# A change to a kernel

A Trainium2 kernel in Tile for eight cores. Each change is traced through the code before it is run; then its result is given, and at the end why.

## The inputs

From the reference program:

~~~python
D_MODEL = 1024
BATCH = 1
SEQ = 1024
DEPTH = 1
POOL_WINDOWS = (2, 4, 8, 16)
POOL_GROUPS = len(POOL_WINDOWS)
POOL_GROUP_DIM = D_MODEL // 8
POOL_WIDTH = POOL_GROUPS * POOL_GROUP_DIM
DN_HEAD_DIM = 128
DN_HEADS = D_MODEL // 128
DN_WIDTH = DN_HEADS * DN_HEAD_DIM
CONV_WIDTH = 4
CHUNK = 64
FFN_HIDDEN = ((8 * D_MODEL // 3) + 127) // 128 * 128
N_SUBLAYERS = 3
RMS_EPS = 1e-6
L2_EPS = 1e-6
MIX_IN_SIZES = (POOL_WIDTH, DN_WIDTH, DN_WIDTH, DN_WIDTH, DN_WIDTH, DN_HEADS, DN_HEADS, D_MODEL, D_MODEL)
MIX_IN_WIDTH = int(sum(MIX_IN_SIZES))
MIX_IN_SPLITS = tuple(int(s) for s in np.cumsum(MIX_IN_SIZES)[:-1])
kernel_name = "hybrid_pool_deltanet_macaron_adaln"
_drawn_inputs = setup_float32
def setup_float32(seed: int = 0) -> dict:
    key = jax.random.key(0)
    ks = jax.random.split(key, 20)
    D, L, F = D_MODEL, DEPTH, FFN_HIDDEN
    def nrm(k, shape, fan_in):
        return jax.random.normal(k, shape, jnp.float32) * fan_in ** -0.5
    x = jax.random.normal(ks[0], (BATCH, SEQ, D), jnp.float32)
    c = jax.random.normal(ks[1], (BATCH, D), jnp.float32)
    ada_w = 0.5 * nrm(ks[2], (L, D, N_SUBLAYERS * 3 * D), D)
    ada_b = 0.01 * jax.random.normal(ks[3], (L, N_SUBLAYERS * 3 * D), jnp.float32)
    norm_g = 1.0 + 0.05 * jax.random.normal(ks[4], (L, N_SUBLAYERS, D), jnp.float32)
    ffn1_w_in = nrm(ks[5], (L, D, 2 * F), D)
    ffn1_w_out = nrm(ks[6], (L, F, D), F)
    ffn2_w_in = nrm(ks[7], (L, D, 2 * F), D)
    ffn2_w_out = nrm(ks[8], (L, F, D), F)
    mix_w_in = nrm(ks[9], (L, D, MIX_IN_WIDTH), D)
    conv_w = nrm(ks[10], (L, CONV_WIDTH, 3 * DN_WIDTH), CONV_WIDTH)
    a_log = jnp.log(jax.random.uniform(ks[11], (L, DN_HEADS), jnp.float32, minval=1.0, maxval=16.0))
    dt = jnp.exp(jax.random.uniform(ks[12], (L, DN_HEADS), jnp.float32,
                                    minval=math.log(1e-3), maxval=math.log(1e-1)))
    dt_bias = dt + jnp.log(-jnp.expm1(-dt))
    dn_norm_g = 1.0 + 0.05 * jax.random.normal(ks[13], (L, DN_HEAD_DIM), jnp.float32)
    pool_w = nrm(ks[14], (L, POOL_GROUPS, POOL_GROUP_DIM, POOL_GROUP_DIM), POOL_GROUP_DIM)
    pool_scale = 1.0 + 0.1 * jax.random.normal(ks[15], (L, POOL_WIDTH), jnp.float32)
    pool_proj = nrm(ks[16], (L, POOL_WIDTH, D), POOL_WIDTH)
    dn_proj = nrm(ks[17], (L, DN_WIDTH, D), DN_WIDTH)
    mix_w_out = nrm(ks[18], (L, D, D), D)
    final_g = 1.0 + 0.05 * jax.random.normal(ks[19], (D,), jnp.float32)
    return {"x": x, "c": c, "ada_w": ada_w, "ada_b": ada_b, "norm_g": norm_g,
            "ffn1_w_in": ffn1_w_in, "ffn1_w_out": ffn1_w_out,
            "ffn2_w_in": ffn2_w_in, "ffn2_w_out": ffn2_w_out,
            "mix_w_in": mix_w_in, "conv_w": conv_w, "a_log": a_log, "dt_bias": dt_bias,
            "dn_norm_g": dn_norm_g, "pool_w": pool_w, "pool_scale": pool_scale,
            "pool_proj": pool_proj, "dn_proj": dn_proj, "mix_w_out": mix_w_out,
            "final_g": final_g}
def setup_float32(seed=0):
    import zlib
    import numpy as np
    out = dict(_drawn_inputs(seed))
    spreads = {}
    factors = {'ada_b': 6.341, 'norm_g': 3.496, 'dn_norm_g': 8.0, 'pool_scale': 3.628}
    for name, (base, spread) in spreads.items():
        noise = np.random.default_rng([zlib.crc32(name.encode()), seed]).standard_normal(out[name].shape)
        drawn = base * np.exp(spread * noise) if base else spread * noise
        out[name] = __import__('jax').numpy.asarray(drawn.astype(out[name].dtype))
    for name, factor in factors.items():
        out[name] = (out[name] * factor).astype(out[name].dtype)
    return out
def setup_inputs():
    return {k: jnp.asarray(v).astype(jnp.bfloat16) for k, v in setup_float32(0).items()}
~~~

## The kernel

This version passes the check below.

~~~python
import numpy as np
import ml_dtypes
from concourse import mybir
import concourse.bass as bass
AF = mybir.ActivationFunctionType
ALU = mybir.AluOpType
BF = mybir.dt.bfloat16
F32 = mybir.dt.float32
AX = mybir.AxisListType
G8 = [list(range(8))]
ALLC = ("core_a", "core_b", "hbm")
T = 1024
D = 1024
TB = 256
NB = T // TB
NT = TB // 128
HS = 352
MT = [(0, 128), (128, 128), (256, 96)]
EPS = 1e-6
def input_shard_spec():
    return {
        "x": (None, None, ALLC),
        "c": (None, ALLC),
        "ada_w": (None, ALLC, None),
        "ffn1_w_out": (None, ALLC, None),
        "ffn2_w_out": (None, ALLC, None),
        "a_log": (None, ALLC),
        "dt_bias": (None, ALLC),
        "pool_proj": (None, None, ALLC),
        "dn_proj": (None, None, ALLC),
        "mix_w_out": (None, None, ALLC),
    }
def _const_bf():
    p = np.arange(128)
    ident = np.eye(128, dtype=np.float32)
    cols = [ident]
    j = p[:, None]
    i = p[None, :]
    for l in range(7):
        m = ((j >> (l + 1)) == (i >> (l + 1))) & (((j >> l) & 1) == 0) & (((i >> l) & 1) == 1)
        cols.append(m.astype(np.float32))
    return np.concatenate(cols, axis=1).astype(ml_dtypes.bfloat16)
def _const_f32():
    p = np.arange(128)
    ident = np.eye(128, dtype=np.float32)
    upper = (p[:, None] <= p[None, :]).astype(np.float32)
    neg = np.where(p[:, None] <= p[None, :], 0.0, -1e30).astype(np.float32)
    return np.concatenate([ident, upper, neg], axis=1)
def _core_table():
    rows = []
    for r in range(8):
        w = 2 ** (1 + r // 2)
        onehot = [1.0 if s == r else 0.0 for s in range(8)]
        cont = [1.0 if w >= 4 else 0.0, 1.0 if w >= 8 else 0.0, 1.0 if w >= 16 else 0.0]
        corr = [w / min(t + 1, w) for t in range(16)]
        rows.append(onehot + cont + [1.0 / w] + corr + [0.0] * 4)
    return np.array(rows, dtype=np.float32)
def kernel(tc, ins, outs):
    nc = tc.nc
    out = outs[0]
    mm = nc.tensor.matmul
    from contextlib import ExitStack
    with ExitStack() as es:
        P1 = es.enter_context(tc.tile_pool(name="const", bufs=1))
        PB = es.enter_context(tc.tile_pool(name="blk", bufs=1))
        PW = es.enter_context(tc.tile_pool(name="work", bufs=2))
        es0 = ExitStack()
        PX = es.enter_context(tc.tile_pool(name="xch", bufs=2))
        P0 = es0.enter_context(tc.tile_pool(name="start", bufs=1))
        PF = es.enter_context(tc.tile_pool(name="pffn", bufs=2, space=bass.MemoryType.PSUM))
        PP = es.enter_context(tc.tile_pool(name="pmix", bufs=2, space=bass.MemoryType.PSUM))
        PS = es.enter_context(tc.tile_pool(name="psml", bufs=2, space=bass.MemoryType.PSUM))
        def ffb():
            return PF.tile([128, 2, 256], F32, name="ffb")
        def ffw():
            return PF.tile([128, 512], F32, name="ffw", tag="ffb")
        def big():
            return PP.tile([128, 512], F32, name="big")
        par = [0]
        def sml():
            return PS.tile([128, 512], F32, name="sml", tag="sml%d" % par[0])
        def smlb():
            return PS.tile([128, 1024], BF, name="smlb", tag="sml%d" % par[0])
        cbf_d = nc.inline_tensor(_const_bf(), name="cbf_d")
        cf_d = nc.inline_tensor(_const_f32(), name="cf_d")
        ct_d = nc.inline_tensor(_core_table(), name="ct_d")
        pid = nc.sync.partition_id()
        MW = TB + 2 * NT
        rows = P0.tile([128, 128], BF, name="rows")
        rows2 = P0.tile([32, 128], BF, name="rows2")
        c1 = P0.tile([1, 128], BF, name="c1")
        idt = P1.tile([128, 128], BF, name="idt")
        cbf = P1.tile([128, 7 * 128], BF, name="cbf")
        cf = P1.tile([128, 3 * 128], F32, name="cf")
        ctab = P1.tile([128, 32], F32, name="ctab")
        adaw = [P0.tile([128, n], BF, name="adaw%d" % i) for i, n in enumerate((2048, 4096))]
        xo = P0.tile([128, 8, 128], BF, name="xo")
        xm = P1.tile([128, NB, MW], BF, name="xm")
        w1i = P1.tile([128, 8, 2, HS], BF, name="w1i")
        w1o = P1.tile([128, 3, 1024], BF, name="w1o", tag="wo")
        w2i = [None]
        w2o = [None]
        wm = P1.tile([128, 8, 834], BF, name="wm")
        dnp = P1.tile([128, 8, 128], BF, name="dnp")
        mxo = P1.tile([128, 8, 128], BF, name="mxo")
        ppj = P0.tile([128, 4, 128], BF, name="ppj")
        plw = P0.tile([128, 4, 128], BF, name="plw")
        fgo = P1.tile([128, 128], BF, name="fgo")
        hsc = P0.tile([128, 2], BF, name="hsc")
        SYNC = mybir.DependencyInfo(mybir.DependencyClass.Sync, mybir.DependencyReason.DATA)
        hist = []
        PACE = 3
        sq_ = nc.sync.dma_start
        aq_ = nc.scalar.dma_start
        def ld(out, in_, **kw):
            d = nc.sync.dma_start(out=out, in_=in_, **kw)
            if len(hist) >= PACE:
                tc.add_manual_dep(d.ins, hist[-PACE].ins.name, SYNC, reason="paced load")
            hist.append(d)
        sq_(out=xo[:], in_=ins["x"][0].rearrange("(p t) n -> p t n", p=128))
        aq_(out=c1[:], in_=ins["c"][:, :])
        d_ada0 = aq_(out=adaw[0][:], in_=ins["ada_w"][0][:, 0:2048])
        sq_(out=idt[:], in_=cbf_d[:, 0:128])
        aq_(out=rows[0:72, :], in_=ins["ada_b"][0].rearrange("(a b) -> a b", b=128))
        aq_(out=rows[72:96, :], in_=ins["norm_g"][0].rearrange("s (a b) -> (s a) b", b=128))
        wv = ins["ffn1_w_in"][0].rearrange("(k p) n -> p k n", p=128)
        sq_(out=w1i[:, :, 0, :], in_=wv[:, :, bass.ds(pid * HS, HS)])
        d_w11 = sq_(out=w1i[:, :, 1, :], in_=wv[:, :, bass.ds(pid * HS + 2816, HS)])
        tc.add_manual_dep(d_w11.ins, d_ada0.ins.name, SYNC, reason="paced load")
        def load_wo(dst, src):
            ld(dst[:, 0:2, :], src[0:256, :].rearrange("(m p) n -> p m n", p=128))
            ld(dst[0:96, 2, :], src[256:352, :])
        def loads():
            load_wo(w1o, ins["ffn1_w_out"][0])
            ld(ctab[:], ct_d[bass.ds(pid, 1), :].partition_broadcast(128))
            ld(adaw[1][:, 0:2048], ins["ada_w"][0][:, 2048:4096])
            ld(adaw[1][:, 2048:4096], ins["ada_w"][0][:, 4096:6144])
            for pt in range(3):
                ld(rows2[pt * 4:pt * 4 + 4, :], ins["conv_w"][0][:, bass.ds(pid * 128 + pt * 1024, 128)])
            ld(rows2[12:13, :], ins["dn_norm_g"][:, :])
            ld(rows2[13:17, :], ins["pool_scale"][0].rearrange("(a b) -> a b", b=128))
            mwv = ins["mix_w_in"][0].rearrange("(k p) n -> p k n", p=128)
            ld(wm[:, :, 768:832], mwv[:, :, bass.ds(pid * 64, 64)])
            ld(wm[:, :, 832:833], mwv[:, :, bass.ds(pid + 4608, 1)], allow_slow_non_contiguous=True)
            ld(wm[:, :, 833:834], mwv[:, :, bass.ds(pid + 4616, 1)], allow_slow_non_contiguous=True)
            for q, off in ((1, 1536), (0, 512), (2, 2560), (3, 3584), (4, 4624), (5, 5648)):
                ld(wm[:, :, q * 128:(q + 1) * 128], mwv[:, :, bass.ds(pid * 128 + off, 128)])
            ld(hsc[:, 0:1], ins["a_log"][0:1, 0:1].partition_broadcast(128))
            ld(hsc[:, 1:2], ins["dt_bias"][0:1, 0:1].partition_broadcast(128))
            ld(cf[:], cf_d[:, :])
            ld(cbf[:], cbf_d[:, 128:1024])
            ld(plw[:], ins["pool_w"][0].rearrange("g c d -> c g d"))
            ld(ppj[:], ins["pool_proj"][0].rearrange("(g d) n -> d g n", d=128))
            ld(dnp[:], ins["dn_proj"][0].rearrange("(k p) n -> p k n", p=128))
            ld(mxo[:], ins["mix_w_out"][0].rearrange("(k p) n -> p k n", p=128))
            ld(fgo[:], ins["final_g"][bass.ds(pid * 128, 128)].unsqueeze(0).partition_broadcast(128))
        ident = idt[:]
        def lmask(l):
            return cbf[:, 128 * l:128 * (l + 1)]
        identf = cf[:, 0:128]
        upperf = cf[:, 128:256]
        negm = cf[:, 256:384]
        onesb = P1.tile([128, 128], BF, name="onesb")
        nc.gpsimd.memset(onesb[:], 1.0)
        nhalf = P1.tile([128, 8], F32, name="nhalf")
        nc.gpsimd.memset(nhalf[:], -0.5)
        onerow = P1.tile([128, TB], BF, name="onerow")
        nc.gpsimd.memset(onerow[:], 1.0)
        S = P1.tile([128, 128], BF, name="S")
        nc.gpsimd.memset(S[:], 0.0)
        qkvr = P1.tile([128, 3, T + 4], BF, name="qkvr")
        nc.gpsimd.memset(qkvr[:, :, 0:4], 0.0)
        xpT = P1.tile([66, T + 16], F32, name="xpT")
        nc.gpsimd.memset(xpT[:, 0:16], 0.0)
        def rsq(dst, src):
            nc.gpsimd.tensor_tensor(dst, src, nhalf[:, 0:src.shape[-1]], ALU.pow)
        strm = [None]
        def exchange(dst, src, kind, pat, st=None):
            with tc.collective(replica_groups=G8, shared_outs=[dst], sems=1, stream=strm[0]) as cc:
                (recv,) = cc.sems
                inc = cc.remote_dma_broadcast_einops(dst, src, remote_sem=recv, **{kind: pat})
                cc.wait_inc(recv, inc, acquire=[dst])
                return cc.last_trigger
        evc = [0]
        def evac(dst, src):
            evc[0] += 1
            if evc[0] % 2:
                nc.vector.tensor_copy(dst, src)
            else:
                nc.scalar.activation(dst, src, AF.Copy)
        def silu2(dst, psrc, th):
            nc.scalar.activation(th, psrc, AF.Tanh, scale=0.5)
            nc.vector.scalar_tensor_tensor(dst, th, 1.0, psrc, ALU.add, ALU.mult)
        def send_x(msg, pq, tag):
            sqo = PW.tile([128, TB], BF, name="sqo")
            nc.vector.tensor_tensor(sqo[:], msg[:, 0:TB], msg[:, 0:TB], ALU.mult)
            for tt in range(NT):
                mm(pq[:, tt:tt + 1], lhsT=sqo[:, tt * 128:(tt + 1) * 128], rhs=onesb[:, 0:1], start=True, stop=True)
            nc.vector.tensor_copy(msg[:, TB:MW].bitcast(F32), pq[:, 0:NT])
            xa = (pl[0] if tag == "xb" else PX).tile([128, 8, MW], BF, name=tag, bufs=3 if tag == "xs" else 2)
            exchange(xa[:].bitcast(F32), msg.bitcast(F32), "repeat", "R p f -> S p R f")
            return xa
        pl = [None]
        def rowbcast(vec, idm):
            pb = sml()
            for tt in range(NT):
                mm(pb[:, tt * 128:(tt + 1) * 128], lhsT=vec[:, tt:tt + 1].broadcast_to([128, 128]), rhs=idm, start=True, stop=True)
            return pb
        def norm_mod(xa):
            st = PW.tile([128, NT], F32, name="st")
            sb_ = PW.tile([128, NT], BF, name="stb")
            nc.vector.tensor_reduce(st[:], xa[:, :, TB:MW].bitcast(F32).rearrange("p r t -> p t r"), AX.X, ALU.add)
            nc.gpsimd.tensor_scalar(st[:], st[:], 1.0 / D, EPS, ALU.mult, ALU.add)
            rsq(sb_[:], st[:])
            pb = rowbcast(sb_, ident)
            rb = PW.tile([128, TB], BF, name="rb")
            nc.scalar.activation(rb[:], pb[:, 0:TB], AF.Copy)
            for k4 in range(2):
                ks_ = slice(k4 * 4, k4 * 4 + 4)
                nc.vector.tensor_tensor(xa[:, ks_, 0:TB], xa[:, ks_, 0:TB], rb[:].unsqueeze(1).broadcast_to([128, 4, TB]), ALU.mult)
            return xa
        pxo = PF.tile([128, 8, 128], BF, name="pxo", tag="ffb")
        for t in range(8):
            nc.tensor.transpose(pxo[:, t, :], xo[:, t, :], ident)
        pxv = pxo[:].rearrange("n t (b p) -> n b p t", b=NB)
        xs = []
        for b in range(NB):
            dst = xm[:, b, 0:TB].rearrange("n (p t) -> n p t", t=8)
            evac(dst, pxv[:, b])
        def stage_x(b):
            pq = big()
            xs.append(send_x(xm[:, b, :], pq, "xs"))
            yield
        csil = P1.tile([128, 1], BF, name="csil")
        cth = P0.tile([128, 1], F32, name="cth")
        csf = P0.tile([128, 1], F32, name="csf")
        pc = smlb()
        nc.tensor.transpose(pc[:, 0:1], c1[:], ident[0:1, 0:1])
        silu2(csf[:], pc[:, 0:1], cth[:])
        nc.vector.tensor_scalar(csil[:], csf[:], 0.5, None, ALU.mult)
        def ada_part(aw, lo, hi, nm):
            n = hi - lo
            pa = ffw()
            for j in range(n):
                mm(pa[:, j:j + 1], lhsT=aw[:, j * 128:(j + 1) * 128], rhs=csil[:], start=True, stop=True)
            am = P1.tile([128, n], F32, name="am" + nm)
            nc.vector.tensor_copy(am[:], pa[:, 0:n])
            ar = P1.tile([128, 8, n], F32, name="ar" + nm)
            trig = exchange(ar[:], am[:], "repeat", "R p f -> S p R f")
            return ar, trig
        rowsT = P1.tile([128, 96], F32, name="rowsT")
        mod = P1.tile([128, 72], F32, name="mod")
        gA = P1.tile([128, 3, 8], F32, name="gA")
        def ada_fin(ar, lo, hi):
            nc.vector.tensor_reduce(mod[:, lo:hi], ar[:].rearrange("p r c -> p c r"), AX.X, ALU.add)
            nc.vector.tensor_add(mod[:, lo:hi], mod[:, lo:hi], rowsT[:, lo:hi])
        def mk_gA(s):
            nc.vector.scalar_tensor_tensor(gA[:, s, :], mod[:, s * 24 + 8:s * 24 + 16], 1.0, rowsT[:, 72 + 8 * s:80 + 8 * s], ALU.add, ALU.mult)
        strm[0] = "ada"
        ar0, trig0 = ada_part(adaw[0], 0, 16, "0")
        hist.extend([trig0] * PACE)
        loads()
        prw = smlb()
        nc.tensor.transpose(prw[:, 0:96], rows[0:96, :], ident[0:96, 0:96])
        nc.vector.tensor_copy(rowsT[:], prw[:, 0:96])
        for b in range(3):
            strm[0] = "blk%d" % b
            next(stage_x(b))
        hg = P1.tile([128, 3], F32, name="hg")
        tmp8 = P1.tile([128, 8], F32, name="tmp8")
        shb = P1.tile([128, 3, 8], BF, name="shb")
        dg = P1.tile([128, 2, 128], BF, name="dg")
        def own_gate(s):
            nc.vector.tensor_mul(tmp8[:], mod[:, s * 24 + 16:s * 24 + 24], ctab[:, 0:8])
            nc.vector.tensor_reduce(hg[:, s:s + 1], tmp8[:], AX.X, ALU.add)
            nc.vector.tensor_scalar(hg[:, s:s + 1], hg[:, s:s + 1], 0.5 if s == 1 else 0.25, None, ALU.mult)
        def fold(w, n, s, eng):
            nc.vector.tensor_copy(shb[:, s, :], mod[:, s * 24:s * 24 + 8])
            br = P1.tile([128, n], BF, name="brow%d" % s, tag="brow%d" % (s % 2))
            nc.gpsimd.memset(br[:], 0.0)
            h_ = n // 2
            pb0, pb1 = ffw(), ffw()
            for k in range(8):
                for c0, pb in ((0, pb0), (h_, pb1)):
                    mm(pb[0:1, 0:h_], lhsT=shb[:, s, k:k + 1], rhs=w[:, k, c0:c0 + h_], start=(k == 0), stop=(k == 7))
                eng.tensor_scalar(w[:, k, :], w[:, k, :], gA[:, s, k:k + 1], 0.0, ALU.mult, ALU.add)
            nc.scalar.activation(br[0:1, 0:h_], pb0[0:1, 0:h_], AF.Copy)
            nc.scalar.activation(br[0:1, h_:n], pb1[0:1, 0:h_], AF.Copy)
            return br
        hs = {}
        def run_norm(b):
            strm[0], par[0] = "blk%d" % b, b % 2
            hs[b] = norm_mod(xs[b])
        run_norm(0)
        strm[0] = "ada"
        ada_fin(ar0, 0, 16)
        mk_gA(0)
        brows = [None] * 3
        brows[0] = fold(w1i[:].rearrange("p k u n -> p k (u n)"), 2 * HS, 0, nc.vector)
        r2T = P1.tile([128, 18], F32, name="r2T")
        cdiag = P1.tile([128, 12, 128], BF, name="cdiag")
        wcomb = P1.tile([64, 8, 128], BF, name="wcomb")
        nalog = P1.tile([128, 1], F32, name="nalog")
        dtb = P1.tile([128, 1], F32, name="dtb")
        dng = r2T[:, 17:18]
        def setup_steps():
            ar1, _ = ada_part(adaw[1], 16, 48, "1")
            aw2 = P0.tile([128, 4096], BF, name="adaw2", tag="adaw1")
            ld(aw2[:, 0:3072], ins["ada_w"][0][:, 6144:9216])
            yield
            ada_fin(ar1, 16, 48)
            mk_gA(1)
            own_gate(0)
            own_gate(1)
            nc.vector.tensor_scalar(dg[:, 0, :], ident, hg[:, 0:1], None, ALU.mult)
            yield
            nc.scalar.activation(nalog[:], hsc[:, 0:1], AF.Exp)
            nc.vector.tensor_scalar(nalog[:], nalog[:], -1.0, None, ALU.mult)
            nc.vector.tensor_copy(dtb[:], hsc[:, 1:2])
            pr2 = smlb()
            nc.tensor.transpose(pr2[:, 0:17], rows2[0:17, :], ident[0:17, 0:17])
            nc.vector.tensor_copy(r2T[:, 0:17], pr2[:, 0:17])
            nc.vector.tensor_scalar(dng, r2T[:, 12:13], 0.5, None, ALU.mult)
            for j in (4, 5, 6, 7, 0, 1, 2, 3, 8, 9, 10, 11):
                nc.gpsimd.tensor_scalar(cdiag[:, j, :], ident, r2T[:, j:j + 1], 0.0, ALU.mult, ALU.add)
            yield
            brows[1] = fold(wm[:], 834, 1, nc.vector)
            yield
            ar2, _ = ada_part(aw2, 48, 72, "2")
            yield
            for g in range(4):
                nc.vector.tensor_scalar(ppj[:, g, :], ppj[:, g, :], r2T[:, 13 + g:14 + g], None, ALU.mult)
            pwT = P0.tile([128, 4, 128], BF, name="pwT")
            ppw = smlb()
            for g in range(4):
                nc.tensor.transpose(ppw[:, g * 128:(g + 1) * 128], plw[:, g, :], ident)
            nc.vector.tensor_copy(pwT[:].rearrange("p g n -> p (g n)"), ppw[:, 0:512])
            for g2 in range(2):
                pwc = sml()
                for q in range(4):
                    r = g2 * 4 + q
                    mm(pwc[0:64, q * 128:(q + 1) * 128], lhsT=pwT[:, r // 2, (r % 2) * 64:(r % 2) * 64 + 64], rhs=ppj[:, r // 2, :], start=True, stop=True)
                nc.vector.tensor_copy(wcomb[:, g2 * 4:g2 * 4 + 4, :].rearrange("p g n -> p (g n)"), pwc[0:64, :])
            es0.close()
            pl[0] = es.enter_context(tc.tile_pool(name="late", bufs=2, reuse_waits="tile"))
            yield
            w2i[0] = P1.tile([128, 8, 2, HS], BF, name="w2i", tag="w1i")
            w2v = ins["ffn2_w_in"][0].rearrange("(k p) n -> p k n", p=128)
            ld(w2i[0][:, :, 0, :], w2v[:, :, bass.ds(pid * HS, HS)])
            ld(w2i[0][:, :, 1, :], w2v[:, :, bass.ds(pid * HS + 2816, HS)])
            w2o[0] = P1.tile([128, 3, 1024], BF, name="w2o", tag="wo")
            load_wo(w2o[0], ins["ffn2_w_out"][0])
            yield
            ada_fin(ar2, 48, 72)
            mk_gA(2)
            own_gate(2)
            nc.vector.tensor_scalar(dg[:, 1, :], ident, hg[:, 2:3], None, ALU.mult)
            brows[2] = fold(w2i[0][:].rearrange("p k u n -> p k (u n)"), 2 * HS, 2, nc.vector)
            yield
        def ffn_hidden(h, wi, brow):
            act = PW.tile([128, 3, TB], BF, name="act")
            for m, (m0, mn) in enumerate(MT):
                p = ffb()
                for u in range(2):
                    for k in range(8):
                        mm(p[0:mn, u, 0:TB], lhsT=wi[:, k, u, m0:m0 + mn], rhs=h[:, k, 0:TB], start=(k == 0), stop=False)
                    mm(p[0:mn, u, 0:TB], lhsT=brow[:, u * HS + m0:u * HS + m0 + mn], rhs=onerow[:], start=False, stop=True)
                sg = PW.tile([128, TB], F32, name="sg")
                silu2(sg[0:mn, :], p[0:mn, 0, 0:TB], sg[0:mn, :])
                nc.vector.tensor_tensor(act[0:mn, m, :], sg[0:mn, :], p[0:mn, 1, 0:TB], ALU.mult)
                yield
            return act
        def ffn_out(act, wo):
            ai = PW.tile([128, 8, TB], BF, name="a2i")
            for s2 in range(4):
                po = ffb()
                for u in range(2):
                    s_ = s2 * 2 + u
                    for m, (m0, mn) in enumerate(MT):
                        mm(po[:, u, 0:TB], lhsT=wo[0:mn, m, s_ * 128:(s_ + 1) * 128], rhs=act[0:mn, m, :], start=(m == 0), stop=(m == 2))
                if s2 == 1:
                    nc.vector.tensor_copy(ai[:, s2 * 2:s2 * 2 + 2, :], po[:])
                else:
                    nc.scalar.activation(ai[:, s2 * 2:s2 * 2 + 2, :], po[:], AF.Copy)
                if s2 == 1:
                    yield
            ao = PW.tile([128, 8, TB], BF, name="a2o")
            exchange(ao[:], ai[:], "rearrange", "R p S f -> S p R f")
            return ao
        BX, DX, MX, MX1 = {}, {}, {}, {}
        S_state = [S]
        ra, rb_ = {}, {}
        def stage_b1(b):
            t0 = b * TB
            P_ = "%d" % (b % 2)
            x1, xa = ra[b]
            h = norm_mod(xa)
            yield
            bm = brows[1]
            PL = pl[0]
            def proj(c0, rows_):
                p = big()
                for k in range(8):
                    mm(p[0:rows_, 0:TB], lhsT=wm[:, k, c0:c0 + rows_], rhs=h[:, k, 0:TB], start=(k == 0), stop=False)
                mm(p[0:rows_, 0:TB], lhsT=bm[:, c0:c0 + rows_], rhs=onerow[:], start=False, stop=True)
                return p
            px = proj(768, 66)
            nc.vector.tensor_copy(xpT[:, 16 + t0:16 + t0 + TB], px[0:66, 0:TB])
            yield
            pba = sml()
            for tt in range(NT):
                nc.tensor.transpose(pba[:, 2 * tt:2 * tt + 2], xpT[64:66, 16 + t0 + tt * 128:16 + t0 + (tt + 1) * 128], identf[64:66, 64:66])
            sc = PW.tile([128, 16, NT], F32, name="sc", bufs=4)
            pbv = pba[:, 0:2 * NT].rearrange("p (t c) -> p c t", c=2)
            BETA, AX_, SP, GG, RK, RQ, BR, BRR, IRK, EG, EKD, NEK, KD, TMP, QSC, NGC = range(16)
            nc.scalar.activation(sc[:, BETA, :], pbv[:, 0, :], AF.Tanh, scale=0.5)
            nc.vector.tensor_scalar(sc[:, BETA, :], sc[:, BETA, :], 1.0, 0.5, ALU.add, ALU.mult)
            nc.vector.tensor_scalar(sc[:, AX_, :], pbv[:, 1, :], dtb[:, 0:1], None, ALU.add)
            nc.vector.scalar_tensor_tensor(sc[:, TMP, :], sc[:, AX_, :], -1.0, sc[:, AX_, :], ALU.mult, ALU.max)
            nc.scalar.activation(sc[:, SP, :], sc[:, TMP, :], AF.Exp, scale=-1.0)
            hy = PW.tile([128, 4, NT], F32, name="hy")
            nc.vector.tensor_scalar(hy[:, 0, :], sc[:, SP, :], -0.306853, 1.0, ALU.mult, ALU.add)
            nc.vector.tensor_mul(hy[:, 0, :], hy[:, 0, :], sc[:, SP, :])
            for _ in range(2):
                nc.scalar.activation(hy[:, 1, :], hy[:, 0, :], AF.Exp)
                nc.vector.scalar_tensor_tensor(hy[:, 2, :], sc[:, SP, :], 1.0, hy[:, 1, :], ALU.add, ALU.add)
                nc.vector.reciprocal(hy[:, 2, :], hy[:, 2, :])
                nc.vector.scalar_tensor_tensor(hy[:, 3, :], sc[:, SP, :], 1.0, hy[:, 1, :], ALU.add, ALU.subtract)
                nc.vector.tensor_mul(hy[:, 3, :], hy[:, 3, :], hy[:, 2, :])
                nc.vector.scalar_tensor_tensor(hy[:, 0, :], hy[:, 3, :], 2.0, hy[:, 0, :], ALU.mult, ALU.add)
            nc.vector.tensor_copy(sc[:, SP, :], hy[:, 0, :])
            nc.vector.scalar_tensor_tensor(sc[:, SP, :], sc[:, AX_, :], 0.0, sc[:, SP, :], ALU.max, ALU.add)
            nc.vector.tensor_scalar(sc[:, GG, :], sc[:, SP, :], nalog[:, 0:1], None, ALU.mult)
            for q in (1, 0, 2):
                p = proj(q * 128, 128)
                dst = qkvr[:, q, 4 + t0:4 + t0 + TB]
                nc.scalar.activation(dst, p[:, 0:TB], AF.Copy)
                yield
            pR = sml()
            for tt in range(NT):
                mm(pR[:, tt * 128:(tt + 1) * 128], lhsT=sc[:, GG, tt:tt + 1].broadcast_to([128, 128]), rhs=upperf, start=True, stop=True)
            pG = sml()
            mm(pG[:, 0:NT], lhsT=upperf, rhs=sc[:, GG, :], start=True, stop=True)
            nc.vector.tensor_copy(sc[:, NGC, :], pG[:, 0:NT])
            rlast = PW.tile([128, NT], F32, name="rlast")
            nc.vector.tensor_copy(rlast[:], pR[:, 0:TB].rearrange("p (t c) -> p t c", c=128)[:, :, 127])
            nc.vector.tensor_sub(sc[:, EKD, :], rlast[:], sc[:, NGC, :])
            dT = PW.tile([128, TB], F32, name="dT")
            for tt in range(NT):
                nc.vector.scalar_tensor_tensor(dT[:, tt * 128:(tt + 1) * 128], pR[:, tt * 128:(tt + 1) * 128], sc[:, NGC, tt:tt + 1], negm, ALU.subtract, ALU.min)
            DT = PW.tile([128, TB], BF, name="DT")
            eR = PW.tile([128, TB], BF, name="eR")
            eL = PW.tile([128, NT], F32, name="eL", bufs=4)
            nc.scalar.activation(DT[:], dT[:], AF.Exp)
            nc.scalar.activation(eR[:], pR[:, 0:TB], AF.Exp)
            nc.scalar.activation(eL[:], rlast[:], AF.Exp)
            nc.scalar.activation(sc[:, EG, :], sc[:, NGC, :], AF.Exp)
            nc.scalar.activation(sc[:, EKD, :], sc[:, EKD, :], AF.Exp)
            cv = []
            for q in (1, 0, 2):
                p = big()
                for j in range(4):
                    o = t0 + 1 + j
                    mm(p[:, 0:TB], lhsT=cdiag[:, q * 4 + j, :], rhs=qkvr[:, q, o:o + TB], start=(j == 0), stop=(j == 3))
                c_ = PW.tile([128, TB], BF, name="cv%d" % q)
                th = PW.tile([128, TB], F32, name="th")
                silu2(c_[:], p[:, 0:TB], th[:])
                cv.append(c_)
                yield
            ks, qs, vs = cv
            pn = sml()
            for w_, src in ((0, ks), (1, qs)):
                s2 = PW.tile([128, TB], BF, name="s2" + P_)
                nc.vector.tensor_tensor(s2[:], src[:], src[:], ALU.mult)
                for tt in range(NT):
                    mm(pn[:, w_ * NT + tt:w_ * NT + tt + 1], lhsT=s2[:, tt * 128:(tt + 1) * 128], rhs=onesb[:, 0:1], start=True, stop=True)
            n2 = PW.tile([128, 2, NT], F32, name="n2")
            n2f = n2[:].rearrange("p a b -> p (a b)")
            nc.vector.tensor_scalar(n2f, pn[:, 0:2 * NT], 0.25, EPS, ALU.mult, ALU.add)
            rkq = sc[:, RK:RQ + 1, :].rearrange("p a b -> p (a b)")
            rsq(rkq, n2f)
            nc.vector.tensor_mul(sc[:, IRK, :], n2[:, 0, :], sc[:, RK, :])
            nc.vector.tensor_scalar(rkq, rkq, 0.5, None, ALU.mult)
            nc.vector.tensor_mul(sc[:, BR, :], sc[:, BETA, :], sc[:, RK, :])
            nc.vector.tensor_mul(sc[:, BRR, :], sc[:, BR, :], sc[:, RK, :])
            nc.vector.tensor_scalar(sc[:, NEK, :], sc[:, EG, :], -1.0, None, ALU.mult)
            nc.vector.tensor_mul(sc[:, KD, :], sc[:, EKD, :], sc[:, RK, :])
            pz = proj(384, 128)
            zs = PW.tile([128, TB], BF, name="zs", bufs=4)
            th = PW.tile([128, TB], F32, name="th")
            silu2(zs[:], pz[:, 0:TB], th[:])
            yield
            pk = smlb()
            for tt in range(NT):
                nc.tensor.transpose(pk[:, tt * 128:(tt + 1) * 128], ks[:, tt * 128:(tt + 1) * 128], ident)
            pv = smlb()
            for tt in range(NT):
                nc.tensor.transpose(pv[:, tt * 128:(tt + 1) * 128], vs[:, tt * 128:(tt + 1) * 128], ident)
            neK = PW.tile([128, NT, 128], BF, name="neK", bufs=4)
            kdN = PW.tile([128, NT, 128], BF, name="kdN", bufs=4)
            vN = PW.tile([128, NT, 128], BF, name="vN", bufs=4)
            for tt in range(NT):
                sl = slice(tt * 128, (tt + 1) * 128)
                nc.scalar.activation(neK[:, tt, :], pk[:, sl], AF.Copy, scale=sc[:, NEK, tt:tt + 1])
                nc.vector.tensor_scalar(kdN[:, tt, :], pk[:, sl], sc[:, KD, tt:tt + 1], None, ALU.mult)
                nc.vector.tensor_scalar(vN[:, tt, :], pv[:, sl], sc[:, IRK, tt:tt + 1], None, ALU.mult)
            tgs = []
            pg = proj(512, 128)
            tg = PW.tile([128, TB], BF, name="tg4")
            nc.scalar.activation(tg[:], pg[:, 0:TB], AF.Tanh, scale=0.5)
            tgs.append(tg)
            yield
            qd = PW.tile([128, TB], BF, name="qd", bufs=4)
            nc.vector.tensor_tensor(qd[:], qs[:], eR[:], ALU.mult)
            pKK = sml()
            for tt in range(NT):
                sl = slice(tt * 128, (tt + 1) * 128)
                mm(pKK[:, sl], lhsT=ks[:, sl], rhs=ks[:, sl], start=True, stop=True)
            pKQ = sml()
            for tt in range(NT):
                sl = slice(tt * 128, (tt + 1) * 128)
                mm(pKQ[:, sl], lhsT=ks[:, sl], rhs=qs[:, sl], start=True, stop=True)
            Bm = PW.tile([128, NT, 128], BF, name="Bm", bufs=4)
            KQ = PW.tile([128, NT, 128], BF, name="KQ", bufs=4)
            for tt in range(NT):
                sl = slice(tt * 128, (tt + 1) * 128)
                nc.vector.scalar_tensor_tensor(Bm[:, tt, :], pKK[:, sl], sc[:, BRR, tt:tt + 1], DT[:, sl], ALU.mult, ALU.mult)
                nc.vector.scalar_tensor_tensor(KQ[:, tt, :], pKQ[:, sl], sc[:, RK, tt:tt + 1], DT[:, sl], ALU.mult, ALU.mult)
            xw = 16 + TB
            base = xpT[0:64, t0:t0 + xw]
            pa = PB.tile([64, 16 + TB], F32, name="pa")
            pb_ = PB.tile([64, 16 + TB], F32, name="pb_")
            nc.gpsimd.tensor_tensor(pa[:, 1:xw], base[:, 1:xw], base[:, 0:xw - 1], ALU.add)
            nc.vector.scalar_tensor_tensor(pb_[:, 3:xw], pa[:, 1:xw - 2], ctab[0:64, 8:9], pa[:, 3:xw], ALU.mult, ALU.add)
            nc.vector.scalar_tensor_tensor(pa[:, 7:xw], pb_[:, 3:xw - 4], ctab[0:64, 9:10], pb_[:, 7:xw], ALU.mult, ALU.add)
            nc.vector.scalar_tensor_tensor(pb_[:, 15:xw], pa[:, 7:xw - 8], ctab[0:64, 10:11], pa[:, 15:xw], ALU.mult, ALU.add)
            if b == 0:
                nc.gpsimd.tensor_mul(pb_[:, 16:32], pb_[:, 16:32], ctab[0:64, 12:28])
            pld = PW.tile([64, TB], BF, name="pld")
            nc.vector.scalar_tensor_tensor(pld[:], pb_[:, 16:xw], ctab[0:64, 11:12], base[:, 16:xw], ALU.mult, ALU.subtract)
            pall = PX.tile([64, 8, TB], BF, name="pall")
            exchange(pall[:], pld[:], "repeat", "R p f -> S p R f")
            pg = proj(640, 128)
            tg = PW.tile([128, TB], BF, name="tg5", bufs=4)
            nc.scalar.activation(tg[:], pg[:, 0:TB], AF.Tanh, scale=0.5)
            tgs.append(tg)
            BX[b] = (sc, Bm, KQ, neK, kdN, vN, qd, zs, tgs, eL, pall, x1)
            yield
        def stage_d(b):
            P_ = "%d" % (b % 2)
            t0 = b * TB
            PL = pl[0]
            BETA, AX_, SP, GG, RK, RQ, BR, BRR, IRK, EG, EKD, NEK, KD, TMP, QSC, NGC = range(16)
            sc, Bm, KQ, neK, kdN, vN, qd, zs, tgs, eL, pall, x1 = BX[b]
            def maskd(l, eng):
                ml = PW.tile([128, NT, 128], BF, name="ml" + P_, bufs=3)
                eng.tensor_tensor(ml[:], Bm[:], lmask(l).unsqueeze(1).broadcast_to([128, NT, 128]), ALU.mult)
                return ml
            m0_ = maskd(0, nc.vector)
            XY = PW.tile([128, 2, NT, 128], BF, name="XY%d" % b)
            nc.vector.tensor_tensor(XY[:, 0], ident.unsqueeze(1).broadcast_to([128, NT, 128]), m0_[:], ALU.subtract)
            pX = smlb()
            for tt in range(NT):
                nc.tensor.transpose(pX[:, tt * 128:(tt + 1) * 128], XY[:, 0, tt, :], ident)
            nc.scalar.activation(XY[:, 1].rearrange("p a b -> p (a b)"), pX[:, 0:TB], AF.Copy)
            yield
            for l in range(1, 7):
                ml = maskd(l, nc.gpsimd)
                pQ = sml()
                for tt in range(NT):
                    mm(pQ[:, tt * 128:(tt + 1) * 128], lhsT=ml[:, tt, :], rhs=XY[:, 1, tt, :], start=True, stop=True)
                Q = PW.tile([128, NT, 128], BF, name="Q%d" % b, bufs=1)
                nw = 2 if l < 6 else 1
                pXY = sml()
                nc.vector.tensor_tensor(Q[:], ident.unsqueeze(1).broadcast_to([128, NT, 128]), pQ[:, 0:TB].rearrange("p (a b) -> p a b", b=128), ALU.subtract)
                nmm = nw * NT
                for i_ in range(nmm):
                    tt = i_ % NT
                    l_, r_ = (Q[:, tt, :], XY[:, 0, tt, :]) if i_ < NT else (XY[:, 0, tt, :], Q[:, tt, :])
                    mm(pXY[:, i_ * 128:(i_ + 1) * 128], lhsT=l_, rhs=r_, start=True, stop=True)
                XYn = PW.tile([128, 2, NT, 128], BF, name="XY%d" % b)
                nc.vector.tensor_copy(XYn[:, 0].rearrange("p a b -> p (a b)"), pXY[:, 0:TB])
                if l < 6:
                    nc.scalar.activation(XYn[:, 1].rearrange("p a b -> p (a b)"), pXY[:, TB:2 * TB], AF.Copy)
                XY = XYn
                yield
            Y = XY[:, 0]
            pW = sml()
            for tt in range(NT):
                mm(pW[:, tt * 128:(tt + 1) * 128], lhsT=neK[:, tt, :], rhs=Y[:, tt, :], start=True, stop=True)
            WT = PW.tile([128, NT, 128], BF, name="WT")
            evac(WT[:].rearrange("p a b -> p (a b)"), pW[:, 0:TB])
            yield
            pO = sml()
            Scur = S_state[0]
            for tt in range(NT):
                sl = slice(tt * 128, (tt + 1) * 128)
                pv_ = sml()
                mm(pv_[:, 0:128], lhsT=Y[:, tt, :], rhs=vN[:, tt, :], start=True, stop=False)
                mm(pv_[:, 0:128], lhsT=WT[:, tt, :], rhs=Scur[:], start=False, stop=True)
                vn = PW.tile([128, 128], BF, name="vn" + P_)
                nc.vector.tensor_scalar(vn[:], pv_[:, 0:128], sc[:, BR, tt:tt + 1], None, ALU.mult)
                pS = sml()
                mm(pS[:, 0:128], lhsT=kdN[:, tt, :], rhs=vn[:], start=True, stop=True)
                mm(pO[:, sl], lhsT=Scur[:], rhs=qd[:, sl], start=True, stop=False)
                mm(pO[:, sl], lhsT=vn[:], rhs=KQ[:, tt, :], start=False, stop=True)
                Sn = PW.tile([128, 128], BF, name="Sn" + P_)
                nc.vector.scalar_tensor_tensor(Sn[:], Scur[:], eL[:, tt:tt + 1], pS[:, 0:128], ALU.mult, ALU.add)
                Scur = Sn
                S_state[0] = Scur
                yield
            so = PW.tile([128, TB], BF, name="so")
            nc.scalar.activation(so[:], pO[:, 0:TB], AF.Square)
            pm = sml()
            for tt in range(NT):
                mm(pm[:, tt:tt + 1], lhsT=so[:, tt * 128:(tt + 1) * 128], rhs=onesb[:, 0:1], start=True, stop=True)
            fo = PW.tile([128, NT], F32, name="fo")
            nc.vector.tensor_scalar(sc[:, QSC, :], sc[:, RQ, :], 128.0 ** -0.5, None, ALU.mult)
            nc.vector.tensor_mul(sc[:, TMP, :], sc[:, QSC, :], sc[:, QSC, :])
            nc.vector.tensor_mul(fo[:], sc[:, TMP, :], pm[:, 0:NT])
            nc.gpsimd.tensor_scalar(fo[:], fo[:], 1.0 / 128, EPS, ALU.mult, ALU.add)
            rsq(fo[:], fo[:])
            nc.vector.tensor_mul(fo[:], fo[:], sc[:, QSC, :])
            og = PW.tile([128, TB], BF, name="og")
            nc.vector.scalar_tensor_tensor(og[:], pO[:, 0:TB], dng, zs[:], ALU.mult, ALU.mult)
            pf = rowbcast(fo, identf)
            ogm = PW.tile([128, TB], BF, name="ogm")
            nc.vector.tensor_tensor(ogm[:], og[:], pf[:, 0:TB], ALU.mult)
            oall = PL.tile([128, 8, TB], BF, name="oall")
            exchange(oall[:], ogm[:], "repeat", "R p f -> S p R f")
            DX[b] = oall
            yield
        def stage_y(b):
            tgs, pall = BX[b][8], BX[b][10]
            ya = big()
            for r in range(8):
                mm(ya[:, 0:TB], lhsT=wcomb[:, r, :], rhs=pall[:, r, :], start=(r == 0), stop=(r == 7))
            m1 = PW.tile([128, TB], BF, name="m1", bufs=4)
            nc.vector.scalar_tensor_tensor(m1[:], tgs[0][:], 1.0, ya[:, 0:TB], ALU.add, ALU.mult)
            MX1[b] = m1
            yield
        def stage_m(b):
            PL = pl[0]
            tgs, x1, oall, m1 = BX[b][8], BX[b][11], DX[b], MX1[b]
            yb = big()
            for r in range(8):
                mm(yb[:, 0:TB], lhsT=dnp[:, r, :], rhs=oall[:, r, :], start=(r == 0), stop=(r == 7))
            m2 = PW.tile([128, TB], BF, name="m2")
            nc.vector.scalar_tensor_tensor(m2[:], tgs[1][:], 1.0, yb[:, 0:TB], ALU.add, ALU.mult)
            mg = PW.tile([128, TB], BF, name="mg")
            nc.vector.tensor_add(mg[:], m1[:], m2[:])
            mall = PL.tile([128, 8, TB], BF, name="mall", bufs=2)
            exchange(mall[:], mg[:], "repeat", "R p f -> S p R f")
            MX[b] = mall
            yield
        def stage_x2(b):
            x1, mall = BX[b][11], MX[b]
            px2 = big()
            for r in range(8):
                mm(px2[:, 0:TB], lhsT=mxo[:, r, :], rhs=mall[:, r, :], start=(r == 0), stop=(r == 7))
            x2 = PW.tile([128, MW], BF, name="x2", bufs=3)
            nc.vector.scalar_tensor_tensor(x2[:, 0:TB], px2[:, 0:TB], hg[:, 1:2], x1[:, 0:TB], ALU.mult, ALU.add)
            rb_[b] = (x2, send_x(x2[:], px2[:, TB:TB + NT], "xb"))
            yield
        def stage_a1(b):
            t0 = b * TB
            if b not in hs:
                hs[b] = norm_mod(xs[b])
                yield
            act = yield from ffn_hidden(hs[b], w1i, brows[0])
            if b + 3 < NB:
                strm[0] = "blk%d" % (b + 3)
                next(stage_x(b + 3))
                strm[0] = "blk%d" % b
            A1X[b] = yield from ffn_out(act, w1o)
        A1X = {}
        def stage_a2(b):
            t0 = b * TB
            ao = A1X[b]
            px1 = big()
            for r in range(8):
                mm(px1[:, 0:TB], lhsT=dg[:, 0, :], rhs=ao[:, r, :], start=(r == 0), stop=False)
            mm(px1[:, 0:TB], lhsT=ident, rhs=xm[:, b, 0:TB], start=False, stop=True)
            x1 = PW.tile([128, MW], BF, name="x1", bufs=4)
            evac(x1[:, 0:TB], px1[:, 0:TB])
            ra[b] = (x1, send_x(x1[:], px1[:, TB:TB + NT], "xa"))
            yield
        def stage_c1(b):
            x2, xa2 = rb_[b]
            t0 = b * TB
            h3 = norm_mod(xa2)
            yield
            act = yield from ffn_hidden(h3, w2i[0], brows[2])
            C1X[b] = yield from ffn_out(act, w2o[0])
        C1X, C2X = {}, {}
        def stage_c2(b):
            x2 = rb_[b][0]
            ao = C1X[b]
            py = big()
            for tt in range(NT):
                sl = slice(tt * 128, (tt + 1) * 128)
                for r in range(8):
                    mm(py[:, sl], lhsT=ao[:, r, sl], rhs=dg[:, 1, :], start=(r == 0), stop=False)
                mm(py[:, sl], lhsT=x2[:, sl], rhs=ident, start=False, stop=True)
            ym = PW.tile([128, MW], BF, name="ym")
            nc.vector.tensor_tensor(ym[:, 0:TB].rearrange("p (t d) -> p t d", d=128), py[:, 0:TB].rearrange("p (t d) -> p t d", d=128), fgo[:].unsqueeze(1).broadcast_to([128, NT, 128]), ALU.mult)
            jk = PW.tile([128, 128], BF, name="jk")
            yss = ym[:, TB:MW].bitcast(F32)
            for tt in range(NT):
                nc.scalar.activation(jk[:], py[:, tt * 128:(tt + 1) * 128], AF.Square, accum_out=yss[:, tt:tt + 1])
            yall = pl[0].tile([128, 8, MW], BF, name="yall", bufs=2)
            exchange(yall[:].bitcast(F32), ym[:].bitcast(F32), "repeat", "R p f -> S p R f")
            C2X[b] = yall
            yield
        def stage_c3(b):
            t0 = b * TB
            yall = C2X[b]
            st = PW.tile([128, NT], F32, name="st")
            nc.vector.tensor_reduce(st[:], yall[:, :, TB:MW].bitcast(F32).rearrange("p r t -> p t r"), AX.X, ALU.add)
            nc.gpsimd.tensor_scalar(st[:], st[:], 1.0 / D, EPS, ALU.mult, ALU.add)
            rsq(st[:], st[:])
            for tt in range(NT):
                fo_ = yall[:, :, tt * 128:(tt + 1) * 128]
                nc.vector.tensor_scalar(fo_, fo_, st[:, tt:tt + 1], None, ALU.mult)
                nc.sync.dma_start(out=out[0, t0 + tt * 128:t0 + (tt + 1) * 128, :].rearrange("p (r d) -> p r d", d=128), in_=fo_)
            yield
        sgen = setup_steps()
        def stage_n(b):
            hs[b] = norm_mod(xs[b])
            yield
        STG = {"n": stage_n, "a": stage_a1, "A": stage_a2, "b": stage_b1, "d": stage_d, "m": stage_m, "y": stage_y, "x": stage_x2, "c": stage_c1, "C": stage_c2, "F": stage_c3}
        WIN = 4
        ENG = (mybir.EngineType.PE, mybir.EngineType.Activation, mybir.EngineType.DVE)
        marks = []
        seen = [len(nc.cur_bb.bb.instructions)]
        last = {}
        def bounded(fn):
            with ExitStack() as st_:
                if len(marks) >= WIN:
                    for ins_ in marks[-WIN].values():
                        st_.enter_context(tc.issue_after(ins_))
                r_ = fn()
            tr = nc.cur_bb.bb.instructions
            for k_ in range(seen[0], len(tr)):
                if tr[k_].engine in ENG:
                    last[tr[k_].engine] = tr[k_]
            seen[0] = len(tr)
            marks.append(dict(last))
            return r_
        gens = {"s": sgen}
        def steps(names):
            for o in names.split():
                o, _, lim = o.partition(":")
                lim = int(lim) if lim else 10 ** 6
                if o == "s":
                    lim = 1
                    strm_, par_ = "ada", 1
                else:
                    b = int(o[1])
                    strm_, par_ = "blk%d" % b, b % 2
                    if o not in gens:
                        gens[o] = STG[o[0]](b)
                for _ in range(lim):
                    strm[0], par[0] = strm_, par_
                    if bounded(lambda: next(gens[o], 0)) == 0:
                        break
                    yield
        def run(g, n=10 ** 6):
            for _ in range(n):
                if next(g, 0) == 0:
                    return False
            return True
        def weave(d0, d1, fill, per):
            g0, g1, gf = steps(d0), steps(d1), steps(fill)
            i = 0
            live = True
            while live:
                live = next(g0, 0) != 0
                if i >= 2:
                    live = (next(g1, 0) != 0) or live
                i += 1
                run(gf, per)
            run(gf)
        run(steps("n1 a0:1 n2 a0:1 s a0:1 a1:1 a0:2 a1:2 s n3 a1:2 A0 a2:3 s a2:2 A1 a3:3 b0:1 s a3:2 s b0:5 A2 b0 b1:1 s s b1:5 y0 A3 b1 b2:6 y1 b2 b3:6 y2 b3 y3"))
        dgen = [steps("d%d:7" % b) for b in range(NB)]
        for _ in range(7):
            for g in dgen:
                run(g, 1)
        run(steps("d0:1 d1:1 d0:2 d0 d1:2 d2:1 d1 d2:2 m0 d3:1 s d2 d3:2 m1 d3 x0 m2 x1 m3 c0:1 c0 x2 c1:1 C0 c1 x3 c2:1 C1 F0 c2 c3:1 F1 c3 C2 F2 C3 F3"))
~~~

## The check

Each version is built for the chip and then run in the instruction-level simulator with its race detector on. The run must end, and the outputs must be finite and agree with the reference within bounds. A version can fail by a data race, a semaphore race, a deadlock, NaN or inf, wrong values, a read of memory that it has not written, or a refusal by the build. The simulator fills memory that was never written with NaN and refuses most reads of bytes that still belong to an earlier tile. Tile gives a tile its slot at its first write; tiles of one tag take their slots in the order in which the code first writes them, while other ready work may be reordered; a deadlock over slots is found when the kernel is built.

## Change 1, to the kernel above

~~~diff
--- before.py
+++ after.py
@@ -197,7 +197,7 @@
             for tt in range(NT):
                 mm(pq[:, tt:tt + 1], lhsT=sqo[:, tt * 128:(tt + 1) * 128], rhs=onesb[:, 0:1], start=True, stop=True)
             nc.vector.tensor_copy(msg[:, TB:MW].bitcast(F32), pq[:, 0:NT])
-            xa = (pl[0] if tag == "xb" else PX).tile([128, 8, MW], BF, name=tag, bufs=3 if tag == "xs" else 2)
+            xa = PX.tile([128, 8, MW], BF, name=tag, bufs=3)
             exchange(xa[:].bitcast(F32), msg.bitcast(F32), "repeat", "R p f -> S p R f")
             return xa
         pl = [None]
@@ -660,7 +660,7 @@
                 mm(px2[:, 0:TB], lhsT=mxo[:, r, :], rhs=mall[:, r, :], start=(r == 0), stop=(r == 7))
             x2 = PW.tile([128, MW], BF, name="x2", bufs=3)
             nc.vector.scalar_tensor_tensor(x2[:, 0:TB], px2[:, 0:TB], hg[:, 1:2], x1[:, 0:TB], ALU.mult, ALU.add)
-            rb_[b] = (x2, send_x(x2[:], px2[:, TB:TB + NT], "xb"))
+            rb_[b] = (x2, send_x(x2[:], px2[:, TB:TB + NT], "xs"))
             yield
         def stage_a1(b):
             t0 = b * TB
@@ -781,9 +781,9 @@
                 i += 1
                 run(gf, per)
             run(gf)
-        run(steps("n1 a0:1 n2 a0:1 s a0:1 a1:1 a0:2 a1:2 s n3 a1:2 A0 a2:3 s a2:2 A1 a3:3 b0:1 s a3:2 s b0:5 A2 b0 b1:1 s s b1:5 y0 A3 b1 b2:6 y1 b2 b3:6 y2 b3 y3"))
+        run(steps("n1 a0:1 n2 a0:1 s a0:1 a1:1 a0:2 a1:2 s n3 a1:2 A0 a2:3 s a2:2 A1 a3:3 b0:1 s a3:2 s b0:4 b0:1 b1:1 b0:1 b1:1 A2 b0:1 b1:1 b0:1 b1:1 s b0:1 b1:1 b0 s b1:1 b2:1 y0 b1:1 b2:1 A3 b1:1 b2:1 b1:1 b2:1 b1:1 b2:1 b1 b2:1 b3:1 y1 b2:1 b3:1 b2:1 b3:1 b2:1 b3:1 b2:1 b3:1 b2 y2 b3 y3"))
         dgen = [steps("d%d:7" % b) for b in range(NB)]
         for _ in range(7):
             for g in dgen:
                 run(g, 1)
-        run(steps("d0:1 d1:1 d0:2 d0 d1:2 d2:1 d1 d2:2 m0 d3:1 s d2 d3:2 m1 d3 x0 m2 x1 m3 c0:1 c0 x2 c1:1 C0 c1 x3 c2:1 C1 F0 c2 c3:1 F1 c3 C2 F2 C3 F3"))
+        run(steps("d0:1 d1:1 d0:2 d0 d1:2 d2:1 d1 d2:2 m0 d3:1 s d2 d3:2 m1 d3 x0 m2 x1 m3 c0:1 x2 c0:1 c1:1 c0 x3 c1:3 c2:1 c1 C0 c2:3 c3:1 c2 F0 C1 c3 F1 C2 F2 C3 F3"))
~~~

### Trace

1. The hunks, in order.
 - `send_x`: every message now lands in `PX.tile(..., name=tag, bufs=3)`. Tag "xa" goes from 2 slots to 3, and "xb" leaves the late pool.
 - `stage_x2`: passes "xs", so its four received tiles join the four of `stage_x` on that tag's 3 slots.
 - First step string: the b stages are interleaved, and A2, A3, y0 and y1 move among them.
 - Last step string: the c stages are interleaved. `x3` now precedes `C0`, and F0 to F3 move.

2. Space. One tile is 8 × 260 × 2 = 4160 bytes per partition. PX gains one (+4160) and late loses two (−8320). Does the start phase overflow? Late still holds oall 8192, mall 8192 and yall 8320, which is 24704 bytes. P0 is about 18 KiB (adaw 4096 + 8192, xo 2048, three 1024-byte tiles, some small ones). The late phase therefore stays the taller one, and it shrinks by 4160.

3. Tag "xs", by first write: xs0, xs1, xs2, xs3, then x0, x1, x2, x3.
 - xs3 takes xs0's slot. `next(stage_x(b + 3))` stands after `ffn_hidden(hs[0], ...)`, xs0's last reader.
 - x0, x1 and x2 take the slots of xs1, xs2 and xs3, whose readers a1, a2 and a3 ended in the first run.
 - x3 takes x0's slot, read by c0. The string has `c0 x3`, so those readers are traced earlier. The shared tag orders cleanly.

4. Tag "xa" with 3 slots: A3 takes A0's slot, read by b0. In the new string b0 finishes before `A3`.

5. The interleaved b stages. pall has 2 slots: b2's needs y0 and b3's needs y1, and both are traced earlier. tg4 has 2 slots: b2 writes its tile at its tenth step, after y0, and b3 after y1. No reader is placed behind its successor here.

6. The moved x3. It also allocates `x2 = PW.tile([128, MW], BF, name="x2", bufs=3)`. Four x2 tiles on three slots make the fourth wait for the first one's release. Who reads the first last? `stage_c2(0)`: `mm(py[:, sl], lhsT=x2[:, sl], rhs=ident, start=False, stop=True)`. That is step `C0`, and the new order is `c0 x3 c1:3 c2:1 c1 C0`. The old string had C0 before x3.

7. Can C0 simply be scheduled ahead of x3's blocked DVE write? PSUM does not forbid it: "big" has two slots, and py could take that of x2's px2. The limit is `bounded`, where each step on PE, Activation and DVE is queued behind `marks[-WIN]`, with WIN = 4. Let the x3 step that yields be mark i.
 - i+1: the exhausted x3 call.
 - i+2, i+3, i+4: c1:3. c1's norm step ran earlier, so these are hidden m = 0, 1, 2.
 - i+5: c2:1.
 - i+6: c1 up to the yield at `s2 == 1`.
 - i+7: the rest of c1, where `next` returns 0 but still records a mark.
 - i+8: C0.

8. Following the PE edges backward: C0's matmuls are behind the last PE instruction in mark i+4, a matmul of c1's third hidden tile. That step's PE instructions are behind mark i's last PE instruction, which is x3's `mm(pq[:, tt:tt + 1], lhsT=sqo..., rhs=onesb...)` with tt = 1. That matmul reads sqo, and sqo reads the `msg[:, 0:TB]` that x3 writes into the fourth x2 tile.

9. The circle closes. The fourth x2 write waits for the first x2 tile's release; the release waits for C0's matmul; that matmul is ordered behind the pq matmul; and the pq matmul needs the fourth x2 write. No choice by the scheduler removes an edge, since the slot count and the `issue_after` edges are fixed.

10. Other late tags, briefly. x1 has 4 slots. yall has 2: F0 precedes C2 and F1 precedes C3. act, a2i and a2o have 2: c2's a2o takes c0's slot, whose reader C0 comes first, and c3's comes after C1. These close.

11. Forecast: the slot cycle between x3 and C0 through the 3-slot x2 tag and the window of four steps is certain on every schedule, and slot allocation meets it while building, before any data is compared. No earlier space or operand fault was found, so a deadlock is expected.

Verdict before the run: it deadlocks (chance of passing: 4 in 100).

### Result

The version deadlocked.

~~~text
concourse.bass_interp.DeadlockException: Deadlock detected!
Tile x2_2925 (needed by I-2926, InstTensorScalarPtr from kernel.py::662) is waiting for a slot of tag 'x2' (without tag= or offset=, a tile's tag is its name) of pool 'work' (bufs=3); all of that tag's slots are held by x2_2694, x2_2733, x2_2784.
Tile a2o_3201 (needed by I-3202, InstRemoteDMABroadcastHostgenTriggerAnt from kernel.py::179) is waiting for a slot of tag 'a2o' (without tag= or offset=, a tile's tag is its name) of pool 'work' (bufs=2); all of that tag's slots are held by a2o_2911, a2o_3052.
If the tiles on a line above must be live at the same time, raise bufs= for their tag or give some of them another tag.
Core 0, ins I-2928, InstTensorTensor from kernel.py::196 deadlocked waiting for instruction I-2926, InstTensorScalarPtr from kernel.py::662 to complete in instruction I-2928
Core 0, ins I-2929, InstMatmult from kernel.py::198 deadlocked waiting for instruction I-2926, InstTensorScalarPtr from kernel.py::662 to complete in instruction I-2929
Core 0, ins I-2929, InstMatmult from kernel.py::198 deadlocked waiting for instruction I-2928, InstTensorTensor from kernel.py::196 to complete in instruction I-2929
Core 0, ins I-2930, InstMatmult from kernel.py::198 deadlocked waiting for instruction I-2926, InstTensorScalarPtr from kernel.py::662 to complete in instruction I-2930
Core 0, ins I-2930, InstMatmult from kernel.py::198 deadlocked waiting for instruction I-2928, InstTensorTensor from kernel.py::196 to complete in instruction I-2930
Core 0, ins I-2930, InstMatmult from kernel.py::198 deadlocked waiting for instruction I-2929, InstMatmult from kernel.py::198 to start in instruction I-2930
Core 0, ins I-2931, InstTensorCopy from kernel.py::199 deadlocked waiting for instruction I-2930, InstMatmult from kernel.py::198 to complete in instruction I-2931
[cut]
~~~

## Trying a fix

Steps 6 to 9 found this: `x2_2925` at line 662 is x3's tile, the three holders belong to x0 to x2, and I-2929 and I-2930 are the pq matmuls. The `a2o_3201` wait likely follows from the stuck C0. A fourth x2 slot keeps the new order.

~~~diff
--- before.py
+++ after.py
@@ -659,5 +659,5 @@
             for r in range(8):
                 mm(px2[:, 0:TB], lhsT=mxo[:, r, :], rhs=mall[:, r, :], start=(r == 0), stop=(r == 7))
-            x2 = PW.tile([128, MW], BF, name="x2", bufs=3)
+            x2 = PW.tile([128, MW], BF, name="x2", bufs=4)
             nc.vector.scalar_tensor_tensor(x2[:, 0:TB], px2[:, 0:TB], hg[:, 1:2], x1[:, 0:TB], ALU.mult, ALU.add)
             rb_[b] = (x2, send_x(x2[:], px2[:, TB:TB + NT], "xs"))
~~~

Exactly four x2 tiles are made, so with `bufs=4` none waits for C0 and the circle opens. C0 then releases the a2o slot that c2 needs. The slot adds 520 bytes per partition before padding, against 4160 saved in the late phase. The remaining risk is a second fault hidden behind this one, in the shared "xs" tag or the interleaved b stages; their slot orders check out. Chance of passing: 87 in 100.

The patched version passed the check.

The pass confirms that the fourth slot opens the circle, with the shared xs tag and the reordered strings kept; no run tested one of those edits without the others, and the patched version was not run on a chip. The try only inferred that the a2o wait followed from C0, and the pass, with that tag untouched, fits it. The patch cures the fault and gives up 520 bytes per partition before padding. Placing `C0` before `x3` would also take this circle away, at the cost of part of the new order; no run tried it on the changed kernel.

## Why change 1 failed

A tile's first write waits for a free slot of its tag, and `issue_after(ins_)` fixes the order on PE, Activation and DVE against the step four marks back. The slot's last reader must therefore not be ordered behind work that needs the waiting tile. Before the change `C0` stood ahead of `x3`, so the first tile's release did not depend on the fourth tile's write, and three slots sufficed.

On a chip. The build stops while the instructions are being ordered, so no program exists and nothing reaches a chip.

The trace in hindsight. The forecast was right. Steps 6 to 9 decided it, and the count i to i+8 recounts correctly.

Step 1 is false in "F0 to F3 move": the tail `C2 F2 C3 F3` stands unchanged, so F0 and F1 are the ones that move.

Step 10's order for `a2o` holds: that tag closes no circle of its own, and its wait is gone in the patched version. Steps 3 to 5, on the tags xs, xa, pall and tg4, fit the pass, since the patched version keeps those edits and alters the slot count of `x2` alone.

To carry over. When the first write of a tile moves ahead of the last reader of the tile whose slot it must take, follow every edge that orders that reader back, here those of the issue window; if they reach work that needs the waiting tile, the build deadlocks.
